# Retiming of the deferred per-head work and of its activation buffers in the value and query projection loops

A Trainium2 kernel in Tile, reviewed for correctness before it was run.

## The reference

~~~python
import math
import jax, jax.numpy as jnp
from jax import lax
import numpy as np
D_MODEL = 1024
BATCH = 1
SEQ = 512
DEPTH = 1
N_META = 16
GDN_HEADS = 8
GDN_DK = 128
GDN_DV = 128
CONV_WIDTH = 4
CHUNK = 64
ATT_HEADS = 8
ATT_KV_HEADS = 2
ATT_HD = 128
ATT_GROUP = ATT_HEADS // ATT_KV_HEADS
IDX_HEADS = 8
IDX_HD = 64
TOPK_MAX = 256
Q_BLOCK = 128
ROPE_THETA = 10000.0
D_FF = 4 * D_MODEL
EPS = 1e-6
GDN_QK_W = GDN_HEADS * GDN_DK
GDN_V_W = GDN_HEADS * GDN_DV
ATT_Q_W = ATT_HEADS * ATT_HD
ATT_KV_W = ATT_KV_HEADS * ATT_HD
SPLITS = (GDN_QK_W, GDN_QK_W, GDN_V_W, GDN_V_W, GDN_HEADS, GDN_HEADS,
          ATT_Q_W, ATT_KV_W, ATT_KV_W, IDX_HEADS * IDX_HD, IDX_HD, IDX_HEADS,
          D_MODEL, D_MODEL)
N_IN = sum(SPLITS)
kernel_name = "hybrid_gdn_dsa_gated_block"
def _rmsnorm(x, g):
    xf = x.astype(jnp.float32)
    y = xf * lax.rsqrt(jnp.mean(xf * xf, axis=-1, keepdims=True) + EPS)
    return (y * g.astype(jnp.float32)).astype(x.dtype)
def _l2norm(x):
    return x * lax.rsqrt(jnp.sum(x * x, axis=-1, keepdims=True) + EPS)
def _rope_tables(pos, dim):
    inv = ROPE_THETA ** (-jnp.arange(0, dim, 2, dtype=jnp.float32) / dim)
    ang = pos.astype(jnp.float32)[:, None] * inv[None, :]
    return jnp.cos(ang), jnp.sin(ang)
def _apply_rope(x, cos, sin):
    half = x.shape[-1] // 2
    xf = x.astype(jnp.float32)
    x1, x2 = xf[..., :half], xf[..., half:]
    c = cos[None, :, None, :]
    s = sin[None, :, None, :]
    return jnp.concatenate([x1 * c - x2 * s, x2 * c + x1 * s], axis=-1).astype(x.dtype)
def _causal_conv(x, w):
    K = w.shape[0]
    T = x.shape[1]
    xp = jnp.pad(x, ((0, 0), (K - 1, 0), (0, 0)))
    y = xp[:, 0:T] * w[0]
    for j in range(1, K):
        y = y + xp[:, j:j + T] * w[j]
    return y
def _gated_delta_rule(q, k, v, beta, g):
    B_, T_, H, dk = q.shape
    dv = v.shape[-1]
    C = CHUNK
    pad = (-N_META) % C
    tail = (-(T_ + pad)) % C
    def padf(a):
        return jnp.pad(a, [(0, 0), (pad, tail)] + [(0, 0)] * (a.ndim - 2))
    q, k, v, beta, g = padf(q), padf(k), padf(v), padf(beta), padf(g)
    N = (T_ + pad + tail) // C
    def vec_chunks(a):
        return a.reshape(B_, N, C, H, a.shape[-1]).transpose(0, 3, 1, 2, 4)
    def sc_chunks(a):
        return a.reshape(B_, N, C, H).transpose(0, 3, 1, 2)
    q, k, v = vec_chunks(q), vec_chunks(k), vec_chunks(v)
    beta, g = sc_chunks(beta), sc_chunks(g)
    gc = jnp.cumsum(g, axis=-1)
    tri_incl = jnp.tril(jnp.ones((C, C), dtype=bool))
    tri_strict = jnp.tril(jnp.ones((C, C), dtype=bool), -1)
    decay = jnp.exp(jnp.where(tri_incl, gc[..., :, None] - gc[..., None, :], -jnp.inf))
    kb = k * beta[..., None]
    A = jnp.where(tri_strict, jnp.einsum('bhncd,bhnsd->bhncs', kb, k) * decay, 0.0)
    eye = jnp.eye(C, dtype=jnp.float32)
    Tm = lax.linalg.triangular_solve(A + eye, jnp.broadcast_to(eye, A.shape),
                                     left_side=True, lower=True, unit_diagonal=True)
    u = jnp.einsum('bhncs,bhnse->bhnce', Tm, v * beta[..., None])
    w = jnp.einsum('bhncs,bhnsd->bhncd', Tm, kb * jnp.exp(gc)[..., None])
    attn = jnp.einsum('bhncd,bhnsd->bhncs', q, k) * decay
    q_dec = q * jnp.exp(gc)[..., None]
    k_tail = k * jnp.exp(gc[..., -1:] - gc)[..., None]
    g_last = jnp.exp(gc[..., -1])
    def to_scan(a):
        return jnp.moveaxis(a, 2, 0)
    xs = (to_scan(q_dec), to_scan(attn), to_scan(u), to_scan(w), to_scan(k_tail), to_scan(g_last))
    def step(S, inp):
        qe, at, u_i, w_i, kt, gl = inp
        v_new = u_i - jnp.einsum('bhcd,bhde->bhce', w_i, S)
        o = jnp.einsum('bhcd,bhde->bhce', qe, S) + jnp.einsum('bhcs,bhse->bhce', at, v_new)
        S = S * gl[..., None, None] + jnp.einsum('bhcd,bhce->bhde', kt, v_new)
        return S, o
    S0 = jnp.zeros((B_, H, dk, dv), jnp.float32)
    _, o = lax.scan(step, S0, xs)
    o = o.transpose(1, 0, 3, 2, 4).reshape(B_, N * C, H, dv)
    return o[:, pad:pad + T_]
def _gdn_branch(q, k, v, z, b_raw, a_raw, conv_w, a_log, dt_bias, norm_w):
    B_, T_, _ = q.shape
    dt = q.dtype
    qkv = jax.nn.silu(_causal_conv(jnp.concatenate([q, k, v], axis=-1), conv_w))
    q, k, v = jnp.split(qkv, [GDN_QK_W, 2 * GDN_QK_W], axis=-1)
    q = q.reshape(B_, T_, GDN_HEADS, GDN_DK).astype(jnp.float32)
    k = k.reshape(B_, T_, GDN_HEADS, GDN_DK).astype(jnp.float32)
    v = v.reshape(B_, T_, GDN_HEADS, GDN_DV).astype(jnp.float32)
    q = _l2norm(q) * (GDN_DK ** -0.5)
    k = _l2norm(k)
    beta = jax.nn.sigmoid(b_raw.astype(jnp.float32))
    g = -jnp.exp(a_log.astype(jnp.float32)) * jax.nn.softplus(a_raw.astype(jnp.float32) + dt_bias.astype(jnp.float32))
    o = _gated_delta_rule(q, k, v, beta, g)
    zf = z.reshape(B_, T_, GDN_HEADS, GDN_DV).astype(jnp.float32)
    o = _rmsnorm(o, norm_w) * jax.nn.silu(zf)
    return o.reshape(B_, T_, GDN_V_W).astype(dt)
def _dsa_branch(q, k, v, qi, ki, wi, rope_att, rope_idx, n_visible):
    B_, T_, _ = q.shape
    cos_a, sin_a = rope_att
    cos_i, sin_i = rope_idx
    q = _apply_rope(q.reshape(B_, T_, ATT_HEADS, ATT_HD), cos_a, sin_a)
    k = _apply_rope(k.reshape(B_, T_, ATT_KV_HEADS, ATT_HD), cos_a, sin_a)
    v = v.reshape(B_, T_, ATT_KV_HEADS, ATT_HD)
    qi = _apply_rope(qi.reshape(B_, T_, IDX_HEADS, IDX_HD), cos_i, sin_i)
    ki = _apply_rope(ki.reshape(B_, T_, 1, IDX_HD), cos_i, sin_i)[:, :, 0]
    wi = wi * ((IDX_HEADS * IDX_HD) ** -0.5)
    kv = jnp.concatenate([k, v], axis=-1)
    topk = min(TOPK_MAX, n_visible // 4)
    nb = -(-T_ // Q_BLOCK)
    Tq = nb * Q_BLOCK
    def to_blocks(a):
        a = jnp.pad(a, [(0, 0), (0, Tq - T_)] + [(0, 0)] * (a.ndim - 2))
        return jnp.moveaxis(a.reshape((B_, nb, Q_BLOCK) + a.shape[2:]), 1, 0)
    key_pos = jnp.arange(T_, dtype=jnp.int32)
    def block(args):
        qb, qib, wib, posb = args
        s = jnp.einsum('bqhd,bsd->bqhs', qib, ki)
        s = jnp.einsum('bqhs,bqh->bqs', jax.nn.relu(s), wib).astype(jnp.float32)
        s = jnp.where(key_pos[None, None, :] <= posb[None, :, None], s, -jnp.inf)
        _, idx = lax.top_k(s, topk)
        kv_sel = jax.vmap(lambda a, i: a[i])(kv, idx)
        k_sel, v_sel = jnp.split(kv_sel, 2, axis=-1)
        qg = qb.reshape(B_, Q_BLOCK, ATT_KV_HEADS, ATT_GROUP, ATT_HD)
        logits = jnp.einsum('bqgrd,bqkgd->bqgrk', qg, k_sel).astype(jnp.float32) * (ATT_HD ** -0.5)
        valid = (idx <= posb[None, :, None])[:, :, None, None, :]
        p = jax.nn.softmax(jnp.where(valid, logits, -jnp.inf), axis=-1).astype(v.dtype)
        o = jnp.einsum('bqgrk,bqkgd->bqgrd', p, v_sel)
        return o.reshape(B_, Q_BLOCK, ATT_Q_W)
    pos_blocks = jnp.arange(Tq, dtype=jnp.int32).reshape(nb, Q_BLOCK)
    out = lax.map(block, (to_blocks(q), to_blocks(qi), to_blocks(wi), pos_blocks))
    return jnp.moveaxis(out, 0, 1).reshape(B_, Tq, ATT_Q_W)[:, :T_]
def setup_inputs(seed: int = 0) -> dict:
    key = jax.random.key(seed)
    ks = jax.random.split(key, 20)
    f32 = jnp.float32
    def nrm(k, shape, scale):
        return jax.random.normal(k, shape, f32) * scale
    def gain(k, shape):
        return 1.0 + 0.02 * jax.random.normal(k, shape, f32)
    dt = jnp.exp(jax.random.uniform(ks[5], (DEPTH, GDN_HEADS), f32, math.log(1e-3), math.log(1e-1)))
    return {
        "x": jax.random.normal(ks[0], (BATCH, SEQ, D_MODEL), f32),
        "meta_tokens": nrm(ks[1], (N_META, D_MODEL), 1.0),
        "pre_mix_norm": gain(ks[2], (DEPTH, D_MODEL)),
        "w_in": nrm(ks[3], (DEPTH, D_MODEL, N_IN), D_MODEL ** -0.5),
        "conv_w": nrm(ks[4], (DEPTH, CONV_WIDTH, 2 * GDN_QK_W + GDN_V_W), CONV_WIDTH ** -0.5),
        "a_log": jnp.log(jax.random.uniform(ks[6], (DEPTH, GDN_HEADS), f32, 1.0, 16.0)),
        "dt_bias": jnp.log(jnp.expm1(dt)),
        "gdn_norm": gain(ks[7], (DEPTH, GDN_DV)),
        "w_branch_gdn": nrm(ks[8], (DEPTH, GDN_V_W, D_MODEL), GDN_V_W ** -0.5),
        "w_branch_dsa": nrm(ks[9], (DEPTH, ATT_Q_W, D_MODEL), ATT_Q_W ** -0.5),
        "w_out": nrm(ks[10], (DEPTH, D_MODEL, D_MODEL), D_MODEL ** -0.5),
        "post_mix_norm": gain(ks[11], (DEPTH, D_MODEL)),
        "pre_mlp_norm": gain(ks[12], (DEPTH, D_MODEL)),
        "w_up": nrm(ks[13], (DEPTH, D_MODEL, D_FF), D_MODEL ** -0.5),
        "w_down": nrm(ks[14], (DEPTH, D_FF, D_MODEL), D_FF ** -0.5),
        "post_mlp_norm": gain(ks[15], (DEPTH, D_MODEL)),
    }
def reference(x, meta_tokens, pre_mix_norm, w_in, conv_w, a_log, dt_bias, gdn_norm,
              w_branch_gdn, w_branch_dsa, w_out, post_mix_norm, pre_mlp_norm, w_up, w_down,
              post_mlp_norm):
    B_, L, _ = x.shape
    meta = jnp.broadcast_to(meta_tokens.astype(x.dtype)[None], (B_, N_META, D_MODEL))
    h = jnp.concatenate([meta, x], axis=1)
    T_ = h.shape[1]
    pos = jnp.arange(T_, dtype=jnp.int32)
    rope_att = _rope_tables(pos, ATT_HD)
    rope_idx = _rope_tables(pos, IDX_HD)
    split_at = [int(i) for i in np.cumsum(SPLITS)[:-1]]
    for l in range(DEPTH):
        n = _rmsnorm(h, pre_mix_norm[l])
        proj = jnp.einsum('btd,dn->btn', n, w_in[l])
        (gq, gk, gv, gz, gb, ga, aq, ak, av, iq, ik, iw, gate_a, gate_b) = jnp.split(proj, split_at, axis=-1)
        y_gdn = _gdn_branch(gq, gk, gv, gz, gb, ga, conv_w[l], a_log[l], dt_bias[l], gdn_norm[l])
        y_dsa = _dsa_branch(aq, ak, av, iq, ik, iw, rope_att, rope_idx, L)
        merged = (jax.nn.sigmoid(gate_a) * jnp.einsum('btv,vd->btd', y_gdn, w_branch_gdn[l])
                  + jax.nn.sigmoid(gate_b) * jnp.einsum('btv,vd->btd', y_dsa, w_branch_dsa[l]))
        mix = jnp.einsum('btd,de->bte', merged, w_out[l])
        h = h + _rmsnorm(mix, post_mix_norm[l])
        n2 = _rmsnorm(h, pre_mlp_norm[l])
        u = jnp.square(jax.nn.relu(jnp.einsum('btd,df->btf', n2, w_up[l])))
        h = h + _rmsnorm(jnp.einsum('btf,fd->btd', u, w_down[l]), post_mlp_norm[l])
    return h[:, N_META:]
_drawn_inputs = setup_inputs
def setup_inputs(seed=0):
    import zlib
    import numpy as np
    out = dict(_drawn_inputs(seed))
    spreads = {}
    factors = {'gdn_norm': 3.797, 'post_mix_norm': 3.79, 'pre_mlp_norm': 13.824, 'post_mlp_norm': 17.705}
    for name, (base, spread) in spreads.items():
        noise = np.random.default_rng([zlib.crc32(name.encode()), seed]).standard_normal(out[name].shape)
        drawn = base * np.exp(spread * noise) if base else spread * noise
        out[name] = __import__('jax').numpy.asarray(drawn.astype(out[name].dtype))
    for name, factor in factors.items():
        out[name] = (out[name] * factor).astype(out[name].dtype)
    return out
~~~

## The kernel before

This version passed the check below.

Parts that the change does not touch are left out, as marked.

~~~python
import math
from contextlib import ExitStack
import numpy as np
import concourse.bass as bass
import concourse.tile as tile
from concourse import mybir
from concourse._compat import with_exitstack
F32 = mybir.dt.float32
F32R = mybir.dt.float32r
I32 = mybir.dt.int32
AF = mybir.ActivationFunctionType
ALU = mybir.AluOpType
AX = mybir.AxisListType
PSUM = bass.MemoryType.PSUM
DRAM = bass.MemoryType.DRAM
P = 128
D = 1024
KT = D // P
NM = 16
L = 512
T = NM + L
HT = T // 2
NH = 8
NT = L // P
DFF = 4096
EPS = 1e-6
BIG = 1e30
TOPK = 128
IDX_H = 8
IDX_D = 64
S4 = {"a": 4 * T, "b": 4 * L}
@with_exitstack
def hybrid_block(ctx: ExitStack, tc: tile.TileContext, io: dict):
    nc = tc.nc
    V, S, G, TE = nc.vector, nc.scalar, nc.gpsimd, nc.tensor
    def pool(name, bufs=1, stack=ctx, **kw):
        return stack.enter_context(tc.tile_pool(name=name, bufs=bufs, **kw))
# ... lines 38 to 49 left out
    def ptile(name, p=None):
        return (p or pp).tile([P, 512], F32, tag="ps", name=name)
    def stile(name):
        return ptile(name, sp)
    def const(name, shape, dt=F32, tag=None):
        return cst.tile(shape, dt, tag=tag or name, name=name)
# ... lines 56 to 58 left out
    tri1 = wk.tile([P, 2, P], F32, tag="tb", name="tri1", bufs=2)
# ... lines 60 to 73 left out
    def wload(src, n, name, room=None):
        raw = wp.tile([P, 1024], F32, tag="raw", name=f"raw_{name}", bufs=2)
        nc.sync.dma_start(raw[:, :n], src)
        if room is None:
            room = [wp.tile([P, 1024], F32R, tag="hl", name=f"{x}_{name}", bufs=5) for x in ("hi", "lo")]
        hi, lo = room
        S.copy(hi[:, :n], raw[:, :n])
        V.tensor_tensor(lo[:, :n], raw[:, :n], f(hi[:, :n]), ALU.subtract)
        return hi, lo
    def rsqrt(out, a, shape, tag):
        p, n = shape
        y, t, h = (wk.tile([P, 40], F32, tag=f"rs_{x}", name=f"{x}_{tag}")[:p, :n] for x in "yth")
# ... lines 86 to 99 left out
    nhi = npool.tile([P, KT, T], F32R, name="nhi")
    nlo = npool.tile([P, KT, T], F32R, name="nlo")
    rb = const("rb", [P, T])
    sqs = wk.tile([P, T], F32, tag="ca", name="sqs", bufs=2)
    xr = slots.tile([P, KT, T], F32, tag="s1", name="xr")
    sq = [slots.tile([P, 4096], F32, tag=("s5", "s6")[x], name=f"sq{x}")[:, : 4 * T].rearrange("p (k t) -> p k t", t=T) for x in range(2)]
    for k in range(KT):
# ... lines 107 to 111 left out
        if k in (0, 2, 4):
            G.tensor_tensor(sq[k // 4][:, k % 4, :], xr[:, k, :], xr[:, k, :], ALU.mult)
        else:
            S.activation(sq[k // 4][:, k % 4, :], xr[:, k, :], AF.Square)
        if k:
            V.tensor_tensor(sqs, sqs if k > 1 else sq[0][:, 0, :], sq[k // 4][:, k % 4, :], ALU.add)
    def token_scales():
        ssn = stile("ssn")
# ... lines 120 to 128 left out
        def rows():
            pb, pc = stile("pb"), stile("pc")
            for t in range(5):
                c, n = tokcols(t)
                dg = wk.tile([P, P], F32, tag="cb", name=f"dg{t}", bufs=2)
# ... lines 134 to 141 left out
    marks, todo = [], []
    def later(keep=0, part=None):
        while len(todo) > keep:
            if part is None:
# ... lines 146 to 149 left out
    def proj_a(w, name, moving=None, m=P, full=True, first=0):
# ... lines 151 to 153 left out
        n2 = (T - first) // 2
        parts = [(ptile(f"pa_{name}_{i}"), first + i * n2, n2) for i in range(2)] if full else [(ptile(f"pa_{name}"), 0, L)]
        for pt, c, n in parts:
            for k in range(KT):
                ws, ms = slice(k * m, (k + 1) * m), slice(base + c, base + c + n)
# ... lines 159 to 161 left out
                if k == KT - 1:
                    marks.append(mark)
        return parts
    misc = const("misc", [96, T])
    G.memset(misc[64:96, :], 0.0)
# ... lines 167 to 179 left out
    scale_rows()
    def small(name, n=5):
        return const(name, [P, n, NH])
    beta, gg, t1, t2, t3 = (small(x) for x in ("beta", "gg", "t1", "t2", "t3"))
    S.activation(t1, sc[:, :, 0:8], AF.Tanh, scale=0.5)
    V.tensor_scalar(beta, t1, 1.0, 0.5, ALU.add, ALU.mult)
    V.tensor_tensor(gg, sc[:, :, 8:16], dtb.rearrange("p (o h) -> p o h", o=1).to_broadcast([P, 5, NH]), ALU.add)
    negabs(t1, gg)
    S.activation(t1, t1, AF.Exp)
    V.tensor_scalar(t2, t1, 2.0, None, ALU.add)
    V.reciprocal(t2, t2)
    V.tensor_tensor(t1, t1, t2, ALU.mult)
    V.tensor_tensor(t2, t1, t1, ALU.mult)
    V.tensor_scalar(t3, t2, 1.0 / 17, None, ALU.mult)
    for d in (15, 13, 11, 9, 7, 5, 3):
        V.scalar_tensor_tensor(t3, t3, 1.0 / d, t2, ALU.add, ALU.mult)
    V.scalar_tensor_tensor(t3, t3, 1.0, t1, ALU.add, ALU.mult)
    V.tensor_scalar(gg, gg, 0.0, None, ALU.max)
    V.scalar_tensor_tensor(gg, t3, 2.0, gg, ALU.mult, ALU.add)
    ea = const("ea", [P, NH])
    S.activation(ea, alog, AF.Exp)
    V.scalar_tensor_tensor(gg, gg, -1.0, ea.rearrange("p (o h) -> p o h", o=1).to_broadcast([P, 5, NH]), ALU.mult, ALU.mult)
    gcp = stile("gcp")
    g4 = gg[:, 1:5, :].rearrange("p a b -> p (a b)")
    TE.matmul(gcp[:, 8:40], tri, g4, start=True, stop=True)
    TE.matmul(gcp[:NM, 0:8], tri[:NM, :NM], gg[:NM, 0, :], start=True, stop=True)
    TE.matmul(gcp[:, 48:80], ones, g4, start=True, stop=True)
    TE.matmul(gcp[:NM, 40:48], ones[:NM, :NM], gg[:NM, 0, :], start=True, stop=True)
    gc, gl = small("gc"), small("gl")
    for dst, o in ((gc, 0), (gl, 40)):
        G.memset(dst[:, 0, :], 0.0)
        V.tensor_copy(dst[:, 1:5, :], gcp[:, o + 8 : o + 40])
        V.tensor_copy(dst[:NM, 0, :], gcp[:NM, o : o + 8])
    egc, egl, kts = small("egc"), small("egl"), small("kts")
    S.activation(egc, gc, AF.Exp)
    S.activation(egl, gl, AF.Exp)
    V.tensor_tensor(kts, gl, gc, ALU.subtract)
    last_exp = S.activation(kts, kts, AF.Exp)
    gtp = stile("gtp")
    TE.transpose(gtp[:32, 0:P], gc[:, 1:5, :].rearrange("p a b -> p (a b)"), ident)
    TE.transpose(gtp[:NH, P : P + NM], gc[:NM, 0, :], ident[:NM, :NM])
    gts = wk.tile([32, P + NM], F32, tag="cb", name="gts", bufs=2)
    V.tensor_copy(gts[:, 0:P], gtp[:32, 0:P])
    V.tensor_copy(gts[:NH, P : P + NM], gtp[:NH, P : P + NM])
    gcd = dr.tile([32, P], F32, name="gcd")
    gcdm = dr.tile([NH, NM], F32, name="gcdm")
    G.dma_start(gcd, gts[:, 0:P])
    G.dma_start(gcdm, gts[:NH, P : P + NM])
    E = slots.tile([P, 32, P], F32, tag="s2", name="E")
    for h in range(NH):
        G.dma_start(E[:, 4 * h : 4 * h + 4, :], gcd.rearrange("(o j h) c -> h o j c", o=1, h=NH)[h].broadcast_to([P, NT, P]))
    zsp = cst.tile([P, 1024], F32, tag="st", name="zsp", bufs=2)[:NM]
    Em, Lmm = (zsp[:, o : o + P].rearrange("p (h s) -> p h s", s=NM) for o in (768, 896))
    G.dma_start(Em, gcdm.rearrange("(o a) b -> o a b", o=1).broadcast_to([NM, NH, NM]))
    V.tensor_tensor(Em, Em, gc[:NM, 0, :].rearrange("p (h o) -> p h o", o=1).to_broadcast([NM, NH, NM]), ALU.subtract)
    negabs(Em, Em)
    def decay_abs(h):
        e = E[:, 4 * h : 4 * h + 4, :]
        V.tensor_tensor(e, e, gc[:, 1:5, h : h + 1].to_broadcast([P, NT, P]), ALU.subtract)
        negabs(e, e)
    silu = []
    def conv(g, c0, parts_of, out, name, wide=False):
        if wide:
            both = wk.tile([P, 2, T], F32, tag="tb", name=f"cb_{name}", bufs=2)
            cv, y = both[:, 0, :], both[:, 1, : T - c0]
        else:
            cv = wk.tile([P, T], F32, tag="cv", name=f"cv_{name}", bufs=2)
            y = wk.tile([P, T], F32, tag="y", name=f"cy_{name}", bufs=2)[:, : T - c0]
        for pt, c, n in parts_of:
            S.copy(cv[:, c : c + n], pt[:, :n])
        f0 = parts_of[0][1]
        V.tensor_tensor(cv[:, f0:], cv[:, f0:], rb[:, f0:], ALU.mult)
        S.activation(y, cv[:, c0:], AF.Copy, scale=convw[:, g, 3:4])
        for s in range(1, 4):
            o = max(c0, s)
            V.scalar_tensor_tensor(y[:, o - c0 :], cv[:, o - s : T - s], convw[:, g, 3 - s : 4 - s], y[:, o - c0 :], ALU.mult, ALU.add)
        with tc.issue_after(last_exp.ins):
            silu.append(S.activation(y if out is None else out, y, AF.Silu))
        return y
    kT = slots.tile([P, NH, T], F32, tag="s1", name="kT")
    ssk = const("ssk", [P, 2, 5, 4])
    G.memset(ssk[:, :, 0, :], 1.0)
    rk = const("rk", [P, 2, 5, 4])
    a1, a2, a3 = (small(x) for x in ("a1", "a2", "a3"))
    LD = 4 * (32 * P + 32)
    ld = [dr.tile([16, LD], F32, name=f"ld{x}") for x in range(2)]
    lam = slots.tile([P, 4096], F32, tag="s6", name="lam")
    lhs = slots.tile([P, 32, P], F32, tag="s3", name="lhs")
    lt = lam[:, 0:1024].rearrange("p (r s) -> p r s", s=32)
    XL = lam[:, 1024:3072].rearrange("p (i c) -> p i c", c=64)
    L1 = lam[:, 3072:4096].rearrange("p (i c) -> p i c", c=32)
    def keys(h):
        w = wload(io["w_k"][h], 1024, f"k{h}")
        parts = proj_a(w, f"k{h}")
        later(1, 0)
        sq = conv(8 + h, 0, parts, kT[:, h, :], f"k{h}", wide=h % 4 > 1)
        S.activation(sq, kT[:, h, :], AF.Square)
        todo.append(lambda: key_norms(h, sq))
    def key_norms(h, sq):
        ps = stile(f"kss{h}")
        for t in range(5):
            c, n = tokcols(t)
            TE.matmul(ps[:n, t : t + 1], sq[:, c : c + n], one, start=True, stop=True)
        x = h // 4
        S.copy(ssk[:, x, 1:5, h % 4], ps[:, 1:5])
        S.copy(ssk[:NM, x, 0, h % 4 : h % 4 + 1], ps[:NM, 0:1])
    def products(x):
        nonlocal last_exp
        h0 = 4 * x
        if x == 0:
            with tc.issue_after(silu[-1].ins):
                for h in range(NH):
                    e = E[:, 4 * h : 4 * h + 4, :]
                    last_exp = S.activation(e, e, AF.Exp)
                last_exp = S.activation(Em, Em, AF.Exp)
        hh = slice(h0, h0 + 4)
        V.tensor_scalar(ssk[:, x], ssk[:, x], EPS, None, ALU.add)
        rsqrt(rk[:, x].rearrange("p a b -> p (a b)"), ssk[:, x].rearrange("p a b -> p (a b)"), (P, 20), f"k{x}")
        V.tensor_tensor(a2[:, :, hh], rk[:, x], beta[:, :, hh], ALU.mult)
        V.tensor_tensor(a1[:, :, hh], a2[:, :, hh], rk[:, x], ALU.mult)
        V.scalar_tensor_tensor(a3[:, :, hh], a1[:, :, hh], -1.0, egc[:, :, hh], ALU.mult, ALU.mult)
        for h in range(h0, h0 + 4):
            gp = stile(f"gp{h}")
            for j in range(NT):
                kt = kT[:, h, NM + j * P : NM + (j + 1) * P]
                TE.matmul(gp[:, j * P : (j + 1) * P], kt, kt, start=True, stop=True)
            for j in range(NT):
                V.scalar_tensor_tensor(lhs[:, 4 * h + j, :], gp[:, j * P : (j + 1) * P], a1[:, 1 + j, h : h + 1], E[:, 4 * h + j, :], ALU.mult, ALU.mult)
        ii = slice(16 * x, 16 * x + 16)
# ... lines 309 to 313 left out
                G.tensor_copy(L1[r2, ii, :], lhs[r2, ii, r1])
            G.tensor_copy(XL[64:128, ii, :], lhs[64:128, ii, 0:64])
    for h in range(NH):
        keys(h)
        if h > 3:
            decay_abs(2 * h - 8)
            decay_abs(2 * h - 7)
    products(0)
    def products_lead():
        gpm = stile("gpm")
        for h in range(NH):
            TE.matmul(gpm[:NM, h * NM : (h + 1) * NM], kT[:, h, 0:NM], kT[:, h, 0:NM], start=True, stop=True)
        for h in range(NH):
            V.scalar_tensor_tensor(Lmm[:, h, :], gpm[:NM, h * NM : (h + 1) * NM], a1[:NM, 0, h : h + 1], Em[:, h, :], ALU.mult, ALU.mult)
    xd = dr.tile([32, 4, 32, 32], F32, name="xd")
    yd = dr.tile([32, 4, 32, 32], F32, name="yd")
    lm_ = dr.tile([NH, NM, NM], F32, name="lm_")
    ym_ = dr.tile([NH, NM, NM], F32, name="ym_")
    def substitute(nlane, n, lt, x, tmp):
        G.memset(x, 0.0)
        G.memset(x.rearrange("p a b -> p (a b)")[:, 0 : n * n : n + 1], 1.0)
        for s in range(n - 1):
            a, b = n - 1 - s, s + 1
            tv = tmp[:, : a * b].rearrange("p (a b) -> p a b", b=b)
            V.tensor_tensor(tv, lt[:, s + 1 :, s : s + 1].to_broadcast([nlane, a, b]), x[:, s : s + 1, :b].to_broadcast([nlane, a, b]), ALU.mult)
            V.tensor_tensor(x[:, s + 1 :, :b], x[:, s + 1 :, :b], tv, ALU.subtract)
            yield
        V.tensor_copy(tmp.rearrange("p (a b) -> p a b", b=n), x.rearrange("p a b -> p b a"))
    Ym = const("Ym", [NM, NH, NM])
    Y = [slots.tile([P, S4[x]], F32, tag=f"s4{x}", name=f"Y{x}")[:, :2048].rearrange("p (i c) -> p i c", c=P) for x in "ab"]
    def inverse():
        lx, ltmp = (wk.tile([P, 1024], F32, tag="tb", name=f"sub{x}", bufs=2) for x in range(2))
        xl = lx.rearrange("p (a b) -> p a b", b=32)
        for x in range(2):
            G.memset(Y[x], 0.0)
        G.memset(XL[0:32, :, 32:64], 0.0)
        yield from substitute(P, 32, lt, xl, ltmp)
        G.dma_start(yd.rearrange("i b r s -> (i b) (r s)"), ltmp)
        G.dma_start(xd.rearrange("i b r s -> (i b) (r s)"), lx)
        for b in (2, 0, 1, 3):
            r = slice(32 * b, 32 * b + 32)
            for x in range(2):
                G.dma_start(Y[x][r, :, r], yd[16 * x : 16 * x + 16, b].rearrange("i s c -> s i c"))
            if b < 3:
                G.dma_start((XL[r, :, r] if b < 2 else L1[r]), xd[:, b].rearrange("i r s -> r i s"))
        yield
        zl, zx = (zsp[:NH, o : o + 256].rearrange("p (a b) -> p a b", b=NM) for o in (0, 256))
        G.dma_start(zl, lm_)
        zt = zsp[:NH, 512:768]
        yield from substitute(NH, NM, zl, zx, zt)
        G.dma_start(ym_.rearrange("h s c -> h (s c)"), zt)
        G.dma_start(Ym, ym_.rearrange("h s c -> s h c"))
    inv = inverse()
    def advance(n):
        for _ in range(n):
            next(inv, None)
    vb = slots.tile([P, 32, P], F32, tag="s5", name="vb")
    vbm = cst.tile([NM, NH, P], F32, tag="st", name="vbm", bufs=2)
    for h in range(NH):
        w = wload(io["w_v"][h], 1024, f"v{h}")
        parts = proj_a(w, f"v{h}")
        later(1, 1)
        vT = conv(16 + h, 0, parts, None, f"v{h}")
        if h == 1:
            products(1)
            products_lead()
            G.dma_start(lm_.rearrange("h r s -> r h s"), Lmm)
            G.affine_select(E, E, pattern=[[0, 32], [1, P]], compare_op=ALU.is_ge, fill=0.0, base=0, channel_multiplier=-1)
        advance(3 if h > 3 else 0)
        def value_rows(h=h, vT=vT):
            ps, pm = stile(f"vtp{h}"), stile(f"vtm{h}")
            for j in range(NT):
                TE.transpose(ps[:, j * P : (j + 1) * P], vT[:, NM + j * P : NM + (j + 1) * P], ident)
            TE.transpose(pm[:NM, 0:P], vT[:, 0:NM], ident)
            for j in range(NT):
                S.mul(vb[:, 4 * h + j, :], ps[:, j * P : (j + 1) * P], a2[:, 1 + j, h : h + 1])
            S.mul(vbm[:, h, :], pm[:NM, 0:P], a2[:NM, 0, h : h + 1])
        todo.append(value_rows)
    qT = slots.tile([P, NH, L], F32, tag="s3", name="qT")
    ssq = const("ssq", [P, NT, NH])
    for h in range(NH):
        w = wload(io["w_q"][h], 1024, f"q{h}")
        q = qT[:, h, :]
        parts = proj_a(w, f"q{h}", first=NM - 4)
        later(1, 1)
        sq = conv(h, NM, parts, q, f"q{h}")
        S.activation(sq, q, AF.Square)
        def scores(h=h, q=q, sq=sq):
            ps = stile(f"qss{h}")
            for j in range(NT):
                TE.matmul(ps[:, j : j + 1], sq[:, j * P : (j + 1) * P], one, start=True, stop=True)
            S.copy(ssq[:, :, h], ps[:, 0:NT])
            pa = stile(f"qk{h}")
            for j in range(NT):
                c = j * P
                TE.matmul(pa[:, c : c + P], kT[:, h, NM + c : NM + c + P], q[:, c : c + P], start=True, stop=True)
            e = E[:, 4 * h : 4 * h + 4, :]
            V.tensor_tensor(e, pa.rearrange("p (j c) -> p j c", c=P), e, ALU.mult)
        todo.append(scores)
        advance(5)
    later()
    rq, rqq = small("rq", NT), small("rqq", NT)
    advance(60)
    V.tensor_scalar(ssq, ssq, EPS, None, ALU.add)
    rsqrt(rq.rearrange("p a b -> p (a b)"), ssq.rearrange("p a b -> p (a b)"), (P, 32), "q")
    V.tensor_scalar(rq, rq, float(P) ** -0.5, None, ALU.mult)
    V.scalar_tensor_tensor(rqq, rq, 1.0 / P, rq, ALU.mult, ALU.mult)
    def rows_part(pt, pairs, lhs, t, cs, first=True, last=True):
        for i, (c, (hi, lo)) in enumerate(pairs):
            for kk in range(2):
                lh, ll = lhs(2 * c + kk, t)
                whi, wlo = (a.rearrange("p (k d) -> p k d", k=2)[:, kk, cs] for a in (hi, lo))
                beg, end = first and i + kk == 0, last and i == len(pairs) - 1 and kk == 1
                TE.matmul(pt, lh, whi, start=beg, stop=False)
                TE.matmul(pt, lh, wlo, start=False, stop=False)
                TE.matmul(pt, ll, whi, start=False, stop=end)
    def proj_half(src, name, lhs, evac, chunks=4, room=lambda: None, order=range(NT)):
        pts = [stile(f"{name}{t}") for t in range(4)]
        for c in range(chunks):
            w = wload(src[c], 1024, f"{name}{c}", room())
            for t in order:
                rows_part(pts[t], [(c, w)], lhs, t, slice(0, 512), c == 0, c == chunks - 1)
        for t in order:
            evac(pts[t], t)
    def proj_rows(src, name, lhs, evac, done, more, room):
        proj_half(src[0], f"{name}a", lhs, lambda pt, t: evac(pt, t, 0, 512, 0))
        ws = [(c, wload(src[1, c], 1024, f"{name}b{c}", room[c])) for c in range(4)]
        for t in range(NT):
            pt = ptile(f"{name}b{t}")
            rows_part(pt, ws, lhs, t, slice(0, 512))
            evac(pt, t, 512, 512, 1)
            done(t, 2)
            if t:
                more(t - 1)
        more(NT - 1)
    gnh = const("gnh", [P, P])
    G.dma_start(gnh, io["gdn_norm"].broadcast_to([P, P]))
    zn = slots.tile([P, NT, D], F32, tag="s6", name="zn")
    def z_products():
        for hf in range(4):
            ws = [wload(io["w_z"][hf, c], 1024, f"z{hf}{c}") for c in range(2)]
            for t in range(NT):
                pt = ptile(f"pb_z{hf}{t}")[:, :256]
                ts = slice(NM + t * P, NM + (t + 1) * P)
                for k in range(KT):
                    whi, wlo = (a[:, (k % 4) * 256 : (k % 4) * 256 + 256] for a in ws[k // 4])
                    TE.matmul(pt, nhi[:, k, ts], whi, start=(k == 0), stop=False)
# ... lines 461 to 464 left out
                zg = wk.tile([P, T], F32, tag=("y", "cv")[t % 2], name=f"zg{hf}{t}", bufs=2)[:, :256]
# ... lines 466 to 480 left out
    Mt = wk.tile([P, 1024], F32, tag="tb", name="Mt", bufs=2)
# ... lines 482 to 504 left out
    for qd in range(4):
        pm, py = stile(f"pm2{qd}"), stile(f"py2{qd}")
        M2 = wk.tile([64, 512], F32, tag="tb", name=f"M2{qd}", bufs=2)
# ... lines 508 to 519 left out
    def ktok(cols, n, col, h0, name):
# ... lines 521 to 523 left out
        kt = wk.tile([P, 512], F32, tag="cc", name=f"kt{name}", bufs=2)[:n].rearrange("p (a b) -> p a b", b=P)
# ... lines 525 to 528 left out
    def recurrence():
        st = cst.tile([P, NH, P], F32, tag="st", name="st_m", bufs=2)
        grp = (0, 4)
        kt = [ktok(slice(0, NM), NM, 0, h0, f"m{h0}") for h0 in grp]
        for a, h0 in enumerate(grp):
# ... lines 534 to 536 left out
            wsb = wk.tile([P, 512], F32, tag="cb", name=f"wm{h0}", bufs=2)[:NM]
# ... lines 538 to 541 left out
        for j in range(NT):
            last = j == NT - 1
            c = slice(NM + j * P, NM + (j + 1) * P)
            st2 = None if last else cst.tile([P, NH, P], F32, tag="st", name=f"st_{j}", bufs=2)
            sso = wk.tile([P, NH], F32, tag="sso", name=f"sso{j}", bufs=2)
            osb = wk.tile([P, NH, P], F32, tag="tb", name=f"osb{j}", bufs=2)
# ... lines 548 to 552 left out
            for h0 in grp:
                R[h0] = wk.tile([P, 512], F32, tag="ca", name=f"R{j}{h0}", bufs=2)
# ... lines 555 to 557 left out
            for h0 in grp:
# ... lines 559 to 561 left out
                wsb[h0] = wk.tile([P, 512], F32, tag="cb", name=f"w{j}{h0}", bufs=2)
# ... lines 563 to 578 left out
            for h0 in grp:
# ... lines 580 to 583 left out
                V.tensor_tensor(o, po, o, ALU.add)
                sq = R[h0]
                S.activation(sq, o, AF.Square)
                V.tensor_reduce(sso[:, h0 : h0 + 4], sq.rearrange("p (a b) -> p a b", b=P), AX.X, ALU.add)
            st = st2
            V.tensor_tensor(sso, sso, rqq[:, j, :], ALU.mult)
            V.tensor_scalar(sso, sso, EPS, None, ALU.add)
            ro = wk.tile([P, NH], F32, tag="ro", name=f"ro{j}", bufs=2)
# ... lines 592 to 601 left out
    def rope_tables(name):
        tb = wk.tile([P, 2, T], F32, tag="tb", name=f"tb_{name}", bufs=2)
# ... lines 604 to 607 left out
    def rope(parts, tb, half, base, out, name, np_=P):
        for pt, c, n in parts:
            u = wk.tile([P, T], F32, tag="y", name=f"ru_{name}{c}", bufs=2)
# ... lines 611 to 619 left out
    ik = cst.tile([P, 2, T], F32R, tag="st", name="ik", bufs=2)
    ikr = wk.tile([P, T], F32, tag="cv", name="ikr", bufs=2)
# ... lines 622 to 626 left out
    iq = slots.tile([P, 8, L], F32R, tag="s1", name="iq")
    def index_queries(m):
        w = wload(io["w_iq"][m], 1024, f"iq{m}")
        r = wk.tile([P, T], F32, tag="cv", name=f"iqr{m}", bufs=2)[:, :L]
# ... lines 631 to 639 left out
    ak = slots.tile([P, S4["a"]], F32R, tag="s4a", name="ak").rearrange("p (x g t) -> p x g t", x=2, g=2)
    mask = slots.tile([P, S4["b"]], F32, tag="s4b", name="mask")[:, : sum(nks)]
    def index_scores(i):
        nk = nks[i]
        parts = [(0, nk)] if nk <= 512 else [(0, nk // 2), (nk // 2, nk // 2)]
        acc = mask[:, offs[i] : offs[i] + nk]
        for h in range(IDX_H):
            qs = slice(i * P, (i + 1) * P)
            r = wk.tile([P, T], F32, tag="ca", name=f"ir{i}{h}", bufs=2)[:, :nk]
            for o, n in parts:
                ps = stile(f"is{i}{h}{o}")
                TE.matmul(ps[:, :n], iq[:, h, qs], ik[:, 0, o : o + n], start=True, stop=False)
# ... lines 652 to 664 left out
    yhi = slots.tile([P, NH, L], F32R, tag="s3", name="yhi")
    ylo = slots.tile([P, NH, L], F32R, tag="s2", name="ylo")
    mg = slots.tile([P, KT, L], F32, tag="s5", name="mg")
# ... lines 668 to 683 left out
    av = [cst.tile([P, 5, 256], F32R, tag="st", name=f"av{x}", bufs=2) for x in range(2)]
    V.memset(misc, 0.0)
    S.copy(av[0][0:96, 4, :], misc[:, 0:256])
    for g in range(2):
        w = wload(io["w_ak"][g], 1024, f"ak{g}")
        r = wk.tile([P, T], F32, tag="cv", name=f"akr{g}", bufs=2)
        rope(proj_a(w, f"ak{g}"), tba, 64, 0, r, f"ak{g}")
        split(ak[:, 0, g, :], ak[:, 1, g, :], r)
    for g in range(2):
        w = wload(io["w_av"][g], 1024, f"av{g}")
        vT = wk.tile([P, T], F32, tag="cv", name=f"avT{g}", bufs=2)
        for pt, c, n in proj_a(w, f"av{g}"):
            V.tensor_tensor(vT[:, c : c + n], pt[:, :n], rb[:, c : c + n], ALU.mult)
        ps, pm = stile(f"avp{g}"), stile(f"avm{g}")
        for t in range(4):
            TE.transpose(ps[:, t * P : (t + 1) * P], vT[:, NM + t * P : NM + (t + 1) * P], ident)
        TE.transpose(pm[:NM, 0:P], vT[:, 0:NM], ident)
        gs = slice(g * P, (g + 1) * P)
        split(av[0][:, 0:4, gs], av[1][:, 0:4, gs], ps.rearrange("p (a b) -> p a b", b=P))
# ... lines 703 to 706 left out
    def queries(g, r_):
        if r_ == 0:
            aq.append(slots.tile([P, 2, 4, L], F32R, tag=("s6", "s3")[g], name=f"aq{g}"))
        w = wload(io["w_aq"][4 * g + r_], 1024, f"aq{g}{r_}")
        query_done(g, r_, proj_a(w, f"aq{g}{r_}", full=False))
    def query_done(g, r_, parts):
        a = aq[g]
        r = wk.tile([P, T], F32, tag="cv", name=f"aqr{g}{r_}", bufs=2)[:, :L]
        rope(parts, tba, 64, NM, r, f"aq{g}{r_}")
        split(a[:, 0, r_, :], a[:, 1, r_, :], r)
    for r_ in range(4):
        queries(0, r_)
    for i in range(NT):
        nk = nks[i]
        mk = mask[:, offs[i] : offs[i] + nk]
        m8 = wk.tile([P, 8], F32, tag="m8", name=f"m8{i}", bufs=2)
        if i == 0:
            rev = wk.tile([P, 512], F32, tag="cc", name="rev", bufs=2)[:, :nk]
# ... lines 725 to 737 left out
    lms = slots.tile([P, 2, 4, T], F32, tag="s1", name="lms")
    scale = float(P) ** -0.5
    pm3 = [wk.tile([P, 512], F32R, tag="cc", name=f"pm3{x}", bufs=2)[0:96, :] for x in range(2)]
    for x in range(2):
        S.copy(pm3[x], misc[:, 0:512])
    sgb = slots.tile([P, KT, L], F32, tag="s2", name="sgb")
    aq.append(slots.tile([P, 2, 4, L], F32R, tag="s3", name="aq1"))
# ... lines 745 to 769 left out
    def softmax(g, i):
        nk = nks[i]
        parts = [(0, nk)] if nk <= 512 else [(0, nk // 2), (nk // 2, nk // 2)]
        qs = slice(i * P, (i + 1) * P)
        a = aq[g]
        lm = lms[:, i % 2, :, :nk]
        mx = wk.tile([P, 3, 4], F32, tag="mx", name=f"mx{i}{g}", bufs=2)
        for r_ in range(4):
            with after_piece():
                init = -3.0e38
                for pi, (o, n) in enumerate(parts):
                    ps = stile(f"as{i}{g}{r_}{o}")
                    TE.matmul(ps[:, :n], a[:, 0, r_, qs], ak[:, 0, g, o : o + n], start=True, stop=False)
# ... lines 783 to 792 left out
        nm, sm, rs = (wk.tile([P, 4], F32, tag=x, name=f"{x}{i}{g}", bufs=2) for x in ("nm", "sm", "rs"))
        V.tensor_scalar(nm, mx[:, len(parts) - 1, :], -scale, None, ALU.mult)
        for r_ in range(4):
            S.activation(lm[:, r_, :], lm[:, r_, :], AF.Exp, bias=nm[:, r_ : r_ + 1], scale=scale, accum_out=sm[:, r_ : r_ + 1])
# ... lines 797 to 808 left out
    def values(g, i, lm):
# ... lines 810 to 813 left out
        for t in range(i + 2):
# ... lines 815 to 828 left out
            else:
                ph = wk.tile([P, 512], F32R, tag="ca", name=f"ph{i}{g}{t}", bufs=2)
                pl = wk.tile([P, 512], F32R, tag="cb", name=f"pl{i}{g}{t}", bufs=2)
# ... lines 832 to 852 left out
    mhi = slots.tile([P, KT, L], F32R, tag="s1", name="mhi")
    mlo_ = [slots.tile([P, S4[x]], F32R, tag=f"s4{x}", name=f"mlo{x}")[:, :2048].rearrange("p (k t) -> p k t", t=L) for x in "ab"]
    mlo = [mlo_[k // 4][:, k % 4, :] for k in range(KT)]
    for m in range(KT):
# ... lines 857 to 865 left out
        tm = wk.tile([P, T], F32, tag="y", name=f"tm{m}", bufs=2)[:, :L]
# ... lines 867 to 869 left out
    h2 = slots.tile([P, NT, D], F32, tag="s3", name="h2")
    gx = slots.tile([P, 4, D], F32, tag="s5", name="gx")
# ... lines 872 to 877 left out
    xs = slots.tile([P, NT, D], F32, tag="s6", name="xs")
# ... lines 879 to 881 left out
    def rms(out, a, t, sc_, name):
        v = wk.tile([P, 1], F32, tag="rv", name=f"rv_{name}", bufs=2)
# ... lines 884 to 888 left out
    def root(out, v, name):
        y, t, h = (wk.tile([P, 1], F32, tag=f"rt_{x}", name=f"{x}_{name}", bufs=2) for x in "yth")
# ... lines 891 to 895 left out
    def mix_done(t, n):
        r1 = wk.tile([P, 1], F32, tag="r1", name=f"r1{t}", bufs=2)
# ... lines 898 to 902 left out
    bop = {x: mp.tile([P, 2, 4, 256], F32R, name=f"bop{x}") for x in ("B11", "B21", "B22", "T1")}
    F = [cst.tile([P, 1024], F32, tag="st", name=f"F0{x}", bufs=2) for x in range(2)] + [wk.tile([P, 1024], F32, tag="tb", name=f"F1{x}", bufs=2) for x in range(2)]
    def fblock(b, t):
        return F[2 * b + t // 2][:, 512 * (t % 2) : 512 * (t % 2) + 512].rearrange("p (k t) -> p k t", t=P)
    def operand(x, t_, src):
        nonlocal last_n2
        if x == "B12" and x not in bop:
            t = slots.tile([P, 2, 2, 4, 256], F32R, tag="s1", name="b12t2")
# ... lines 911 to 924 left out
    def token_sums():
# ... lines 926 to 935 left out
        t4 = [cst.tile([P, 1024], F32R, tag="st", name=f"t4{x}", bufs=2) for x in range(2)]
# ... lines 937 to 941 left out
    def mlp_scale():
        sm = wk.tile([P, NT], F32, tag="s1", name="s1n", bufs=2)
# ... lines 944 to 949 left out
    def o_evac(pt, t, c0, n, i):
        cs = slice(c0, c0 + n)
        V.tensor_tensor(h2[:, t, cs], pt, gpost[:, cs], ALU.mult)
        jk = wk.tile([P, T], F32, tag="ca", name=f"jk{i}{t}", bufs=2)[:, :n]
# ... lines 954 to 956 left out
    room = quarters_of(slots.tile([P, 4, 1024], F32R, tag="s2", name="oroom"))
    proj_rows(io["w_out"], "o", lambda k, t: (mhi[:, k, t * P : (t + 1) * P], mlo[k][:, t * P : (t + 1) * P]), o_evac, mix_done, mix_more,
              (room[0:2], room[2:4], None, None))
    gfin = [wk.tile([P, 512], F32, tag="cc", name=f"gfin{x}", bufs=2) for x in range(2)]
    for x in range(2):
        G.dma_start(gfin[x], io["post_mlp_norm"][:, 512 * x : 512 * x + 512].broadcast_to([P, 512]))
    acc_ = [slots.tile([P, S4[x]], F32, tag=f"s4{x}", name=f"macc{x}")[:, :2048].rearrange("p (t d) -> p t d", d=D) for x in "ab"]
    acc = [acc_[t // 2][:, t % 2, :] for t in range(NT)]
    ss3 = const("ss3", [P, NT, 4])
    NG = DFF // 512
# ... lines 967 to 969 left out
    def pair(name):
# ... lines 971 to 975 left out
        hi = wp.tile([P, 1024], F32R, tag="hl", name=f"hi_{name}", bufs=5)
        return [hi, side["lo"] if x == 2 and "lo" in side else wp.tile([P, 1024], F32R, tag="hl", name=f"lo_{name}", bufs=5)]
    def up_block(i, k, g):
        return io["w_up"][4 * g + 2 * i : 4 * g + 2 * i + 2, :, 512 * k : 512 * k + 512].rearrange("m p c -> p m c")
    def load(raw, i, k, g):
        nc.sync.dma_start(raw.rearrange("p (m c) -> p m c", m=2), up_block(i, k, g))
    def parts(raw, room):
        split(room[0], room[1], raw)
        return room
    def product(pt, w, b, start):
        b = [x.rearrange("p (k t) -> p k t", t=256) for x in b] if isinstance(b, list) else [b[:, 0], b[:, 1]]
# ... lines 987 to 992 left out
    def copied(pt, tag, name):
        t = wk.tile([P, T], F32, tag=tag, name=name, bufs=2)[:, :L]
        S.copy(t, pt)
        return t
    def hidden(g, i, j, a, b=None):
        u = wk.tile([P, T], F32, tag="y", name=f"u{g}{i}{j}", bufs=2)[:, :L]
# ... lines 999 to 1006 left out
    def up_plain(g):
        early = quarters_of(slots.tile([P, 4, 1024], F32R, tag="s2", name="eroom"))
        ws = [wload(io["w_up"][4 * g + m], 1024, f"up{g}{m}", (early[0:2], early[2:4], None, None)[m]) for m in range(4)]
        us[g] = slots.tile([P, 2, 4, L], F32R, tag="s6", name=f"u{g}")
# ... lines 1011 to 1022 left out
    def up(g):
        nm = f"up{g}"
        if g == 1:
            R = {"21": gx[:, 2, :], "22": gx[:, 3, :]}
            for x in ("11", "12"):
                R[x] = wp.tile([P, 1024], F32, tag="raw", name=f"raw_{nm}{x}", bufs=2)
        else:
            R = {x: side["R"][:, i, :] for i, x in enumerate(("11", "12", "21", "22"))}
        if "S" not in side:
            side["S"] = wk.tile([P, 1024], F32, tag="tb", name="Ssum", bufs=2)
            side["lo"] = wk.tile([P, 1024], F32R, tag="tb", name="lo_side", bufs=2)
# ... lines 1034 to 1036 left out
        X = ptile(f"{nm}X")
        product(X, parts(R["11"], pair(f"{nm}A11")), bop["B11"], True)
        E1 = copied(X, "cb", f"E1{g}")
        us[g] = slots.tile([P, 2, 4, L], F32R, tag="s2", name=f"u{g}")
        V.tensor_tensor(s_, R["21"], R["22"], ALU.add)
        Y = ptile(f"{nm}Y")
        product(Y, parts(s_, pair(f"{nm}S1")), bop["T1"], True)
        E5 = copied(Y, "ca", f"E5{g}")
        V.tensor_tensor(s_, s_, R["11"], ALU.subtract)
        product(X, parts(s_, pair(f"{nm}S2")), bop["T2"], False)
        U = copied(X, "cv", f"U{g}")
        V.tensor_tensor(s_, R["12"], s_, ALU.subtract)
        product(Y, parts(s_, pair(f"{nm}S4")), bop["B22"], False)
        hidden(g, 0, 1, U, Y)
        V.tensor_tensor(R["21"], R["11"], R["21"], ALU.subtract)
        product(X, parts(R["21"], pair(f"{nm}S3")), bop["T3"], False)
        hidden(g, 1, 1, E5, X)
        Z = ptile(f"{nm}Z")
        product(Z, parts(R["12"], pair(f"{nm}A12")), bop["B21"], True)
        hidden(g, 0, 0, E1, Z)
        product(X, parts(R["22"], pair(f"{nm}A22")), bop["T4"], False)
        hidden(g, 1, 0, X)
    def lhs(gs):
# ... lines 1060 to 1062 left out
    def down(gs):
# ... lines 1064 to 1070 left out
        for hf in range(2):
            c0 = 2 * (gs[0] % 2)
            n = 2 * len(gs)
            proj_half(io["w_down"][g // 2][hf][c0 : c0 + n], f"d{g}{hf}", lhs(gs), lambda pt, t: evac(pt, t, hf), n, lambda: pair("d"), (2, 3, 0, 1))
    def down_last(g):
        def d_evac(pt, t, c0, n, i, end):
            a = acc[t][:, c0 : c0 + n]
            V.tensor_tensor(a, a, pt, ALU.add)
            jk = wk.tile([P, T], F32, tag="ca", name=f"jd{i}{t}", bufs=2)[:, :n]
            if end:
                V.tensor_tensor_reduce(out=jk, in0=a, in1=a, scale=1.0, scalar=0.0, op0=ALU.mult, op1=ALU.add, accum_out=ss3[:, t, i : i + 1])
            else:
                S.activation(jk, a, AF.Square, accum_out=ss3[:, t, i : i + 1])
            G.tensor_tensor(a, a, gfin[c0 // 512][:, c0 % 512 : c0 % 512 + n], ALU.mult)
        def out(t, n):
            r3 = wk.tile([P, 1], F32, tag="r1", name=f"r3{t}", bufs=2)
# ... lines 1087 to 1110 left out
    side["pair"] = quarters_of(slots.tile([P, 4, 1024], F32R, tag="s5", name="side_pair"))[0:2]
    turn = 3
    side["R"] = slots.tile([P, 4, 1024], F32, tag="s6", name="R")
# ... lines 1114 to 1121 left out
def layout(x, meta_tokens, pre_mix_norm, w_in, conv_w, a_log, dt_bias, gdn_norm, w_branch_gdn, w_branch_dsa, w_out,
           post_mix_norm, pre_mlp_norm, w_up, w_down, post_mlp_norm):
    def cols(w, c0, n, width=P):
        k = w.shape[0] // P
        a = np.asarray(w)[:, c0 : c0 + n * width].reshape(k, P, n, width)
        return a.transpose(2, 1, 0, 3).reshape(n, P, k * width)
    w = np.asarray(w_in)[0]
# ... lines 1129 to 1144 left out
    def table(dim):
# ... lines 1146 to 1150 left out
        return np.stack([np.tile(np.concatenate([c, c]), (r, 1)), np.tile(np.concatenate([-s, s]), (r, 1))], axis=1).astype(np.float32)
# ... lines 1152 to 1161 left out
OUT = "out"
def kernel(**inputs):
# ... lines 1164 to 1167 left out
    io = {k: nc.dram_tensor(k, a.shape, mybir.dt.from_np(a.dtype), kind="ExternalInput").ap() for k, a in arrays.items()}
    io[OUT] = nc.dram_tensor(OUT, (L, D), F32, kind="ExternalOutput").ap()
# ... lines 1170 to 1174 left out
~~~

## The change

The change defers each head's follow-up work (key norms, value transposes, query norms and scores) by one more head in the value and query loops, and lets it issue after the first half of the current projection instead of the second. TensorE should then find the convolution and SiLU results ready and should not wait for them between projections. Each result now lives longer, so `conv` takes a `room` argument and the loops alternate between the tags `y` and `ca`, which gives four slots in place of two.

~~~diff
--- before.py
+++ after.py
@@ -237,15 +237,15 @@
         e = E[:, 4 * h : 4 * h + 4, :]
         V.tensor_tensor(e, e, gc[:, 1:5, h : h + 1].to_broadcast([P, NT, P]), ALU.subtract)
         negabs(e, e)
     silu = []
-    def conv(g, c0, parts_of, out, name, wide=False):
+    def conv(g, c0, parts_of, out, name, wide=False, room="y"):
         if wide:
             both = wk.tile([P, 2, T], F32, tag="tb", name=f"cb_{name}", bufs=2)
             cv, y = both[:, 0, :], both[:, 1, : T - c0]
         else:
             cv = wk.tile([P, T], F32, tag="cv", name=f"cv_{name}", bufs=2)
-            y = wk.tile([P, T], F32, tag="y", name=f"cy_{name}", bufs=2)[:, : T - c0]
+            y = wk.tile([P, T], F32, tag=room, name=f"cy_{name}", bufs=2)[:, : T - c0]
         for pt, c, n in parts_of:
             S.copy(cv[:, c : c + n], pt[:, :n])
         f0 = parts_of[0][1]
         V.tensor_tensor(cv[:, f0:], cv[:, f0:], rb[:, f0:], ALU.mult)
@@ -371,10 +371,10 @@
     vbm = cst.tile([NM, NH, P], F32, tag="st", name="vbm", bufs=2)
     for h in range(NH):
         w = wload(io["w_v"][h], 1024, f"v{h}")
         parts = proj_a(w, f"v{h}")
-        later(1, 1)
-        vT = conv(16 + h, 0, parts, None, f"v{h}")
+        later(2, 0)
+        vT = conv(16 + h, 0, parts, None, f"v{h}", room=("y", "ca")[h % 2])
         if h == 1:
             products(1)
             products_lead()
             G.dma_start(lm_.rearrange("h r s -> r h s"), Lmm)
@@ -394,10 +394,10 @@
     for h in range(NH):
         w = wload(io["w_q"][h], 1024, f"q{h}")
         q = qT[:, h, :]
         parts = proj_a(w, f"q{h}", first=NM - 4)
-        later(1, 1)
-        sq = conv(h, NM, parts, q, f"q{h}")
+        later(2, 0)
+        sq = conv(h, NM, parts, q, f"q{h}", room=("y", "ca")[h % 2])
         S.activation(sq, q, AF.Square)
         def scores(h=h, q=q, sq=sq):
             ps = stile(f"qss{h}")
             for j in range(NT):
~~~

## The check

The check is the build for the chip, then a run in the instruction-level simulator with its race detector on. The run must end, and the outputs must be finite and agree with the reference within bounds. The ways it can end:

A. it passes
B. a data race: two accesses to the same memory (SBUF, PSUM or DRAM) that nothing orders, a PSUM bank conflict among them
C. a semaphore race: a wait that different increments can meet, or an increment or clear that is not ordered with a wait and can change what the wait sees
D. deadlock or hang: instructions wait on each other for ever, whether the build finds the cycle, the simulator stops, or the run times out
E. NaN or inf turns up in an output or on the way
F. wrong values: finite, but they differ from the reference by more than the check allows
G. a read of memory that was never written or still holds another tile's data, or an access out of bounds
H. the build refuses the kernel: no space, an operand or instruction that the hardware rules do not allow, or a check of the builder such as low-precision accumulation
I. the chip stops the program with an error

## The review, before the run

**Queue order, the main risk.** `later(keep, part)` pops `todo` until only `keep` entries remain. The changed calls alter which closures have been emitted at each point of the program. Tile orders accesses by the order in which the code emits them, so a consumer emitted before its producer gets no wait on that producer.

Here is the queue, with kn = `key_norms`, vr = `value_rows`.

- Every `keys(h)` calls `later(1, 0)` and then appends, so the key loop ends with [kn6, kn7]. `products(0)` needs kn0 to kn3, and all four have been emitted.
- Old value loop: h=0 pops kn6 and h=1 pops kn7. `products(1)` follows in the same trip, with all of kn4 to kn7 emitted.
- New value loop, h=0: the length is 2, so `later(2, 0)` pops nothing. The append gives [kn6, kn7, vr0].
- New value loop, h=1: the length is 3, so only kn6 is popped. [kn7, vr0] remains, and then `if h == 1: products(1)` runs.
- kn7 is popped only at h=2, after `products(1)`.

**What `products(1)` reads.** Its first instruction is `V.tensor_scalar(ssk[:, x], ssk[:, x], EPS, None, ALU.add)` with x=1, over 5×4 columns on 128 partitions.

The writers of that half are `G.memset(ssk[:, :, 0, :], 1.0)`, which covers only t=0, and the two `S.copy` lines in `key_norms` for heads 4 to 7. Head 7 supplies `ssk[:, 1, 1:5, 3]`, and that copy has not been emitted. Four columns on 128 partitions, 512 words, are therefore read before any write.

`ssk` is a `const` tile with a tag of its own, and no shown line initialises those columns. The simulator's fill there is NaN. Reordering cannot help: the late copy from kn7 overwrites bytes that were already read, so it is held behind the read.

If the run continued, the NaN would pass through `rsqrt` into `rk`. From there it reaches `a1`, `a2` and `a3` for head 7, then `lhs` and the triangular inverse. The late copy would only put a raw sum into `ssk` after `rk` was computed.

**Slots of `y` and `ca`.** `value_rows(h)` is now emitted at trip h+3, before that trip's `conv`. At most three results are live, for example v0, v1 and v2 during trip 2. Even heads use `y` and odd heads use `ca`, so each tag holds at most two, with `bufs=2`. Keys 4 and 5 used `y`, and kn4 and kn5 were emitted inside the key loop. `sqs`, the earlier `ca` tile, is finished. This is safe.

**Key 7's squared tile.** `wide=h % 4 > 1` puts keys 6 and 7 in `tb`. The next shown `tb` users are `lx` and `ltmp`, first written when `advance(3)` starts at h=4, after kn7 at h=2. There is no slot cycle.

**Value to query hand-over.** The value loop ends with [vr5, vr6, vr7]. q0 pops vr5, q1 pops vr6 and q2 pops vr7. q0 in `y` sits beside v6, and q1 in `ca` beside v7. This is safe.

**Query scores.** The loop ends with s5, s6 and s7 pending. The bare `later()` drains them before `V.tensor_scalar(ssq, ssq, EPS, ...)`, so `ssq` is complete. `E` was masked by `affine_select` at value h=1, before any `scores` closure.

**Marks.** `proj_a` with `full=True` appends one mark per half, so part 0 and part 1 both exist. Part 0 only relaxes the issue point. Data waits still come from the tiles.

**PSUM.** No tile count or accumulation flag changes. Each `stile` is still allocated, filled and evacuated inside one closure.

**Shapes.** Both tags already carry `[P, T]` fp32 tiles, so there is no extra SBUF and no new operand form.

The place that deserves the least trust is `products(1)` at value trip 1, which reads `ssk` with `key_norms(7)` still queued. The remaining doubt is whether the stop is reported as the unwritten read or as the NaN that the read returns. The earliest event is the read.

A 2%, B 1%, C 0%, D 2%, E 37%, F 2%, G 54%, H 1%, I 1%.

Forecast: G

## The result

The version read memory that it had not written, or went out of bounds.

~~~text
RuntimeError: Attempt to read data for sbuf tensor ssk_331 (id: 51) accessed memory that's partially uninitialized
~~~

## The repair

A later version passed the same check. Against the failing version:

~~~diff
--- before.py
+++ after.py
@@ -366,19 +366,19 @@
     inv = inverse()
     def advance(n):
         for _ in range(n):
             next(inv, None)
     vb = slots.tile([P, 32, P], F32, tag="s5", name="vb")
     vbm = cst.tile([NM, NH, P], F32, tag="st", name="vbm", bufs=2)
     for h in range(NH):
         w = wload(io["w_v"][h], 1024, f"v{h}")
         parts = proj_a(w, f"v{h}")
-        later(2, 0)
+        later(1 if h < 2 else 2, 0)
         vT = conv(16 + h, 0, parts, None, f"v{h}", room=("y", "ca")[h % 2])
         if h == 1:
             products(1)
             products_lead()
             G.dma_start(lm_.rearrange("h r s -> r h s"), Lmm)
             G.affine_select(E, E, pattern=[[0, 32], [1, P]], compare_op=ALU.is_ge, fill=0.0, base=0, channel_multiplier=-1)
         advance(3 if h > 3 else 0)
         def value_rows(h=h, vT=vT):
             ps, pm = stile(f"vtp{h}"), stile(f"vtm{h}")
~~~

## Why

The change altered how many deferred closures remain queued when `products(1)` is emitted. One closure still in the queue was a producer that `products(1)` needs.

Each `keys(h)` runs `later(1, 0)` and then `todo.append(lambda: key_norms(h, sq))`. Counted over eight trips, keys(2) to keys(7) pop the norms of heads 0 to 5. The key loop therefore ends with [kn6, kn7], where kn is `key_norms` and vr is `value_rows`.

| Value trip | Before, `later(1, 1)` | Failing, `later(2, 0)` | Repaired |
|---|---|---|---|
| h=0 | pops kn6 | pops nothing | pops kn6 |
| h=1 | pops kn7, then `products(1)` | pops kn6, then `products(1)` | pops kn7, then `products(1)` |
| h=2 | pops vr0 | pops kn7 | pops nothing |
| h=3 | pops vr1 | pops vr0 | pops vr0 |

In the failing version `products(1)` reaches `V.tensor_scalar(ssk[:, x], ssk[:, x], EPS, None, ALU.add)` with kn7 still queued. That read takes 5×4 = 20 columns per partition.

`G.memset(ssk[:, :, 0, :], 1.0)` wrote 4 of them, those at t=0. `S.copy(ssk[:, x, 1:5, h % 4], ps[:, 1:5])` for heads 4, 5 and 6 wrote 12. The remaining 4 belong to head 7 and were unwritten on all 128 partitions. This matches "ssk_331 (id: 51) accessed memory that's partially uninitialized".

Tile cannot help. It orders accesses from the order of emission, so the late copy is a write after that read, not a producer for it.

The repair is one line, `later(1 if h < 2 else 2, 0)`. Keeping one entry at h=0 and h=1 restores the old drain of kn6 and kn7 ahead of `products(1)`. At h=2 it keeps two, so nothing is popped and the queue reaches the depth the change wanted. From h=3 on, the emissions equal those of the failing version.

This cures the order itself. A wider memset of `ssk` would only have silenced the message, because head 7's norms would still be missing when `rsqrt` ran. By the same count, keeping one entry at h=1 alone would also drain kn7 in time (not run).

The `room` argument, the `y`/`ca` alternation, the move from part 1 to part 0 and `later(2, 0)` in the query loop all stay in the version that passed. None of them causes this fault.

The message names the tensor but neither the instruction nor the columns, so those come from the count above. Part of the body of `later` is left out. The count assumes that it pops from the front of the queue, as the old order requires.

## On a chip

Yes. By the code, `rk` for key head 7 would be computed from whatever bytes lay in those `ssk` columns, and from the memset's 1.0 in place of the norms of the 16 lead tokens, so head 7 would be scaled wrongly with no wait to prevent it. This rests on the code; what the unwritten SBUF bytes would hold on a chip is not shown.

## The review in hindsight

The review was right in cause and letter. The deciding step was to write the queue out trip by trip: "The length is 3, so only kn6 is popped. [kn7, vr0] remains, and then `if h == 1: products(1)` runs." It then set the writers of `ssk[:, 1]` against the columns read and found four columns with no writer.

It also closed the attractive wrong suspect, the lifetime of the `y` and `ca` slots, by counting live results. The passing version keeps those lines.

One effect is missing. At t=0 the late closure also leaves the 1.0 from the memset in place of head 7's lead-token norms. That value is written, so no check for unwritten memory would report it.

The 37% on E was generous, given that the review itself said "The earliest event is the read."

## What to carry to other kernels

When a change defers queued work by one more step, write out the queue at every point where inline code consumes a result of that queue, above all in the first trips, where entries from the previous loop are still waiting. Under Tile a consumer emitted before its producer gets no wait on that producer, because dependencies follow the order of emission. Fix the drain count; do not initialise the buffer instead, since a memset then hides the message and leaves the data wrong.
